# A change to a kernel

A Trainium2 kernel in raw Bass. Each change is traced through the code before it is run; then its result is given, and at the end why.

## The inputs

From the reference program:

~~~python
D_MODEL = 1024
BATCH = 1
SEQ = 256
DEPTH = 2
RMS_EPS = 1e-6
Q_BLOCK = 128
MLA_HEADS = 4
MLA_NOPE = 64
MLA_ROPE = 32
MLA_V = 64
MLA_Q_LORA = 256
MLA_KV_LORA = 128
MLA_WIDTH = MLA_HEADS * MLA_V
ROPE_THETA = 10000.0
GDN_HEADS = 4
GDN_DK = 128
GDN_DV = 128
GDN_CONV = 4
GDN_CHUNK = 64
GDN_WIDTH = GDN_HEADS * GDN_DV
MOBA_HEADS = 4
MOBA_DH = 64
MOBA_BLOCK = 256
MOBA_TOPK = 3
MOBA_WIDTH = MOBA_HEADS * MOBA_DH
T5_BUCKETS = 32
T5_MAX_DIST = 2048
MIX_WIDTH = MLA_WIDTH + GDN_WIDTH + MOBA_WIDTH
IN_SIZES = (
    MLA_Q_LORA, MLA_KV_LORA, MLA_ROPE, MLA_WIDTH,
    GDN_HEADS * GDN_DK, GDN_HEADS * GDN_DK, GDN_WIDTH, GDN_WIDTH,
    GDN_HEADS, GDN_HEADS,
    MOBA_WIDTH, MOBA_WIDTH, MOBA_WIDTH, MOBA_WIDTH,
)
IN_COLS = sum(IN_SIZES)
DEPTH_2 = 4
N_MIXERS = 3
PLE_DIM = 256
D_FF = 2816
EPS = 1e-6
HG_HEADS = 8
HG_DK = D_MODEL // HG_HEADS
HG_DV = D_MODEL // HG_HEADS
HG_CHUNK = 64
ML_HEADS = 4
ML_DQK = D_MODEL // 2 // ML_HEADS
ML_DV = D_MODEL // ML_HEADS
def setup_inputs(seed=0):
    out = dict(first_inputs(seed))
    for name, value in second_inputs(seed + 1).items():
        if name != "x":
            out[name + "_2"] = value
    return out
def setup_inputs(seed=0):
    import zlib
    import numpy as np
    out = dict(_drawn_inputs(seed))
    spreads = {}
    factors = {'norm_w': 3.719,
     'mla_q_norm': 8.0,
     'mla_kv_norm': 8.0,
     'gdn_norm_w': 6.54,
     'hg_lower_bounds_2': 2.766,
     'hg_g_norm_2': 4.325,
     'ml_norm_2': 7.71,
     'sw_q_norm_2': 8.0,
     'sw_k_norm_2': 8.0,
     'sw_sinks_2': 178.112}
    for name, (base, spread) in spreads.items():
        noise = np.random.default_rng([zlib.crc32(name.encode()), seed]).standard_normal(out[name].shape)
        drawn = base * np.exp(spread * noise) if base else spread * noise
        out[name] = __import__('jax').numpy.asarray(drawn.astype(out[name].dtype))
    for name, factor in factors.items():
        out[name] = (out[name] * factor).astype(out[name].dtype)
    return out
~~~

## The kernel

This version passes the check below. Parts that the changes do not touch are left out, as marked.

~~~python
import numpy as np
from contextlib import ExitStack
import concourse.bass as bass
from concourse import mybir
F32 = mybir.dt.float32
F32R = mybir.dt.float32r
ALU = mybir.AluOpType
ACT = mybir.ActivationFunctionType
AX = mybir.AxisListType
P = 128
S = 256
TT = S // P
# ... lines 13 to 37 left out
    def at(self, value):
        return self.sem, value
class Kernel:
# ... lines 41 to 45 left out
    def sb(self, name, shape, dt=F32):
        return self.ctx.enter_context(self.nc.sbuf_tensor(name, shape, dt))
# ... lines 48 to 114 left out
        self.at, self.parts = 0, {}
# ... lines 116 to 174 left out
    adds, at, late = k.adds, k.x_at, k.late
# ... lines 176 to 200 left out
class Inner:
# ... lines 202 to 213 left out
    def sum(self, pe):
# ... lines 215 to 217 left out
        for m in (0, 6, 7):
            for tt in range(TT):
                mm = pe.matmul(k.ps_sum[:, TT + tt:TT + tt + 1], self.squares[:, m, tt * P:(tt + 1) * P], k.ones[:, 0:1],
                               start=False, stop=(m == 7), skip_group_check=True)
        return mm
    def root(self, pool):
        k, step = self.k, self.k("inner_step")
        pool.tensor_tensor(k.inner_col[:, :], k.mean_sq[:, :], k.powers[:, 0:TT], ALU.pow).then_inc(*step.up())
        for a, b, op in ((k.inner_col, k.inner_col, ALU.mult), (k.outer_col, k.inner_sq, ALU.mult),
                         (k.outer_col, k.eps, ALU.add), (k.outer_col, k.powers[:, 0:TT], ALU.pow)):
# ... lines 228 to 230 left out
        return pool.tensor_tensor(k.rcol[:, :], k.outer_col[:, :], k.inner_col[:, :], ALU.mult)
    def turned(self, pe):
        k = self.k
        pe.wait_ge(*k("rstd_col").at(k.norms))
        pe.wait_ge(*k("rstd_ready").at(k.norms))
        for tt in range(TT):
            mm = pe.transpose(k.ps_sum[:, tt * P:(tt + 1) * P], k.inner_col[:, tt:tt + 1].to_broadcast([P, P]), k.ident)
        mm.then_inc(*k("inner_rows").up())
    def to_x(self, dve):
        k = self.k
        dve.wait_ge(*k("inner_rows").at(1))
        dve.tensor_copy(self.rows, k.ps_sum[:, 0:S]).then_inc(*k("inner_ready").up())
# ... lines 243 to 246 left out
def sum_squares(k, pe, n=None, summed=None):
# ... lines 248 to 252 left out
    for m in tiles:
        for tt in range(TT):
            mm = pe.matmul(k.ps_sum[:, tt:tt + 1], k.xn[:, m, tt * P:(tt + 1) * P], k.ones[:, 0:1],
# ... lines 256 to 259 left out
def root_in(k, act, n=None):
    n = n or k.norms
    act.wait_ge(*k("sum_sq_col").at(n))
    if k.inner:
        act.activation(k.inner_sq[:, :], k.ps_sum[:, TT:2 * TT], ACT.Copy, scale=1.0 / D)
    act.activation(k.mean_sq[:, :], k.ps_sum[:, 0:TT], ACT.Identity, scale=1.0 / D, bias=k.eps[:, 0:1])\
       .then_inc(k("mean_sq_col").sem, 1)
def spread_root(k, n=None):
    n = n or k.norms
    @k.block.gpsimd
    def _(pool):
# ... lines 271 to 273 left out
        else:
            ins = pool.tensor_tensor(k.rcol[:, :], k.mean_sq[:, :], k.powers[:, 0:TT], ALU.pow)
        ins.then_inc(k("rstd_col").sem, 1)
def rstd_rows(k, pe, n=None):
# ... lines 278 to 281 left out
    for tt in range(TT):
        mm = pe.transpose(k.ps_sum[:, tt * P:(tt + 1) * P], k.rcol[:, tt:tt + 1].to_broadcast([P, P]), k.ident)
    mm.then_inc(k("rstd_rows").sem, 1)
def take_rstd(k, dve, n=None):
    n = n or k.norms
    dve.wait_ge(*k("rstd_rows").at(n))
    dve.tensor_copy(k.rstd[:, :], k.ps_sum[:, 0:S]).then_inc(k("rstd_ready").sem, 1)
def ffn(k):
# ... lines 290 to 385 left out
    def _(dve):
        def tile(t, i):
# ... lines 388 to 390 left out
            if t == 0:
                take_rstd(k, dve)
                dve.wait_ge(*k("rstd_ready").at(k.norms))
            dve.wait_ge(k.chunk_done.sem, g + 2 + i * TURN)
            gu = k.ps_gu[t % 2][:, :].rearrange("p (n t) -> p n t", n=2)
            dve.tensor_tensor(gu, gu, k.rstd[:, :].unsqueeze(1).to_broadcast([P, 2, S]), ALU.mult).then_inc(sc.sem, 1)
# ... lines 397 to 414 left out
    k.used += 3 * FT
    k.late = ([k.used - 1 + AHEAD], [k.used - 2 + AHEAD, k.used - 1 + AHEAD])
    k.gu_read, k.slot = [hr.made()] * 2, 0
    residual(k, 0.5)
def residual(k, scale):
    xr = k("x_ready")
    before = xr.made()
    def add(dve, j):
        if j == 0:
            dve.wait_ge(*before)
        if j < KD // 2 - 1:
            dve.wait_ge(*bank_at[j])
        else:
            dve.wait_ge(*done)
        dve.scalar_tensor_tensor(out=k.x[:, 2 * j:2 * j + 2, :], in0=k.ps_acc[:, j, :].rearrange("p (m t) -> p m t", m=2),
                                 scalar=scale, in1=k.x[:, 2 * j:2 * j + 2, :],
                                 op0=ALU.mult, op1=ALU.add).then_inc(xr.sem, 1)
    bank_at = [k("acc_bank_done").made(KD // 2 - 2 - j) for j in range(KD // 2 - 1)]
    done = k.chunk_done.at(k.used)
    k.adds = add
    xr.n += KD // 2
    k.x_at = [xr.made(KD // 2 - 1 - m // 2) for m in range(KD)]
def split_p(k, layer):
    ph, pl = k("p_hi_ready"), k("p_lo_ready")
    @k.block.gpsimd
    def _(pool):
        pool.wait_ge(*k("p_loaded").made())
        if k.p_read:
            pool.wait_ge(*k.chunk_done.at(k.p_read))
        pool.tensor_copy(k.h_hi[:, 2:4, :], k.p_all[:, layer, :, :]).then_inc(*ph.up())
        pool.wait_ge(*ph.made())
        pool.tensor_tensor(k.h_lo[:, 2:4, :], k.p_all[:, layer, :, :], k.h_hi[:, 2:4, :], ALU.subtract).then_inc(*pl.up())
def ple(k, layer, next_gain):
    block = k.block
    c0 = k.used
    xr, pl = k("x_ready"), k("p_lo_ready")
    gate, prod = k("ple_gate_ready"), k("ple_gated")
    g0, r0 = gate.n, prod.n
    hi_at, lo_at, scaled = k.xn_hi_at, k.xn_lo_at, k("ple_scaled")
    z0, x0, x_at = scaled.n, xr.n, k.x_at
    xn_hi, xn_lo = k.xn_hi, k.xn_lo
    free = k.gu_read
    gc = lambda m: c0 + 2 + m
    p_hi, p_lo = k.h_hi[:, 2:4, :], k.h_lo[:, 2:4, :]
    out = lambda m: (k.ps_gu[0], k.ps_gu[1], k.ps_misc)[m % 3][:, 0:S]
    proj = lambda m: k.ps_acc[:, m // 2, (m % 2) * S:(m % 2 + 1) * S]
    n, summed = k.norms, k.summed
    nxt = None if next_gain is None else Norm(k, next_gain)
    xr.n += KD
    after = [xr.at(x0 + m + 1) for m in range(KD)]
    @block.tensor
    def _(pe):
        pe.wait_ge(*pl.made())
        for j in range(2):
            k.wait_chunk(pe, c0 + j)
        for m in range(KD):
            pe.wait_ge(*x_at[m])
            for j in range(2):
                mm = k.products(pe, proj(m), (c0 + j) % NS, m * P, P,
                                p_hi[:, j, :], p_lo[:, j, :], False, j == 1, start=(j == 0 and m % 2 == 0))
                if m == KD - 1:
                    mm.then_inc(k.chunk_done.sem, 1)
        for m in range(2):
            k.wait_chunk(pe, gc(m))
            pe.wait_ge(*free[m])
        for j in range(KD):
            pe.wait_ge(*hi_at[j])
            for m in range(2):
                k.with_hi(pe, out(m), gc(m) % NS, j * P, P, xn_hi[:, j, :], j == 0)
        sum_squares(k, pe, n, summed)
        for j in range(KD):
            pe.wait_ge(*lo_at[j])
            for m in range(2):
                mm = k.with_lo(pe, out(m), gc(m) % NS, j * P, P, xn_lo[:, j, :], j == KD - 1)
                if j == KD - 1:
                    mm.then_inc(k.chunk_done.sem, 1)
        rstd_rows(k, pe, n)
        for m in range(2, KD):
            k.wait_chunk(pe, gc(m))
            pe.wait_ge(*(gate.at(g0 + m - 2) if m > 2 else k("misc_free").made()))
# ... lines 495 to 500 stand in the diff
        act.preload_act_table(ACT.Sigmoid)
        for j in range(3):
            k.hi(act, c0 + j + AHEAD)
        root_in(k, act, n)
        for m in range(KD):
            if m < KD - 1:
                k.hi(act, c0 + 3 + m + AHEAD)
            act.wait_ge(*scaled.at(z0 + m + 1))
            if m >= 2:
                act.wait_ge(*prod.at(r0 + m - 1))
            act.activation(k.s[:, m % 2, :], out(m), ACT.Sigmoid).then_inc(*gate.up())
            if m and nxt:
                nxt.split_hi(act, m - 1, after[m - 1])
                nxt.square(act, m - 1, after[m - 1])
        if nxt:
            nxt.split_hi(act, KD - 1, after[KD - 1])
            nxt.square(act, KD - 1, after[KD - 1])
    spread_root(k, n)
    @block.vector
    def _(dve):
        for j in range(3):
            k.lo(dve, c0 + j + AHEAD)
        take_rstd(k, dve, n)
        dve.wait_ge(*k("rstd_ready").at(n))
        for m in range(KD):
            dve.wait_ge(*k.chunk_done.at(gc(m) + 1))
            dve.tensor_tensor(out(m), out(m), k.rstd[:, :], ALU.mult).then_inc(*scaled.up())
            if m < KD - 1:
                k.lo(dve, c0 + 3 + m + AHEAD)
            if m and nxt:
                nxt.split_lo(dve, m - 1)
            if nxt and m in (5, 7):
                nxt.fold_step(dve, m // 2 - 2)
            dve.wait_ge(*gate.at(g0 + m + 1))
            if m >= 2:
                dve.wait_ge(*after[m - 2])
            dve.tensor_tensor(k.h[:, m % 2, :], k.s[:, m % 2, :], proj(m), ALU.mult).then_inc(*prod.up())
            dve.wait_ge(*prod.at(r0 + m + 1))
            dve.tensor_tensor(k.x[:, m, :], k.x[:, m, :], k.h[:, m % 2, :], ALU.add).then_inc(xr.sem, 1)
        if nxt:
            nxt.split_lo(dve, KD - 1)
            nxt.fold_step(dve, 2)
    k.x_at = after
    k.used += 2 + KD
    k.p_read = c0 + 2
    k.gu_read, k.slot = [gate.at(g0 + KD - 1 + n) for n in range(2)], 0
    if nxt:
        nxt.made()
def load_p(k, io):
    @k.block.scalar
    def _(act):
        act.wait_ge(*k("logits_ready").made())
        act.dma_start(k.p_all[:, :, :, :], io["p"]).then_inc(*k("p_loaded").up_dma())
def setup(nc, ctx, io, n_chunks, n_vec, n_const=1):
    k = Kernel(nc, ctx, n_chunks)
    k.w_dram = io["w"]
    k.w_raw = k.sb("w_raw", [P, NR, CH])
    k.w_hi = k.sb("w_hi", [P, NS, CH], F32R)
    k.sb("low_apart", [P, LOW_APART])
    k.w_lo = k.sb("w_lo", [P, NS, CH], F32R)
    k.sb("x_apart", [P, X_APART])
    k.xh = [k.sb(f"xn_hi{b}", [P, KD, S], F32R) for b in range(2)]
    k.xl = [k.sb(f"xn_lo{b}", [P, KD, S], F32R) for b in range(2)]
    k.h_hi = k.sb("h_hi", [P, 4, S], F32R)
    k.h_lo = k.sb("h_lo", [P, 4, S], F32R)
    k.lat_hi, k.lat_lo = k.h_hi[:, 0:3, :], k.h_lo[:, 0:3, :]
    k.x = k.sb("x_res", [P, KD, S])
    k.xn = k.sb("xn", [P, KD, S])
    k.cur, k.read_until, k.p_read = 1, [0, 0], 0
    k.rstd = k.sb("rstd", [P, S])
    k.rcol = k.sb("rstd_columns", [P, TT])
    k.mean_sq = k.sb("mean_square_columns", [P, TT])
    k.powers = k.sb("powers", [P, 2 * TT])
    k.latent_col = k.sb("latent_columns", [P, 2 * TT])
    k.eps = k.sb("eps", [P, TT])
    k.inner_sq, k.inner_col, k.outer_col = (k.sb(n, [P, TT]) for n in ("inner_square_columns", "inner_columns", "outer_columns"))
    k.both_gains = k.sb("both_gains", [P, KD])
    k.inner = None
    k.norms = 0
    k.s = k.sb("silu", [P, 2, S])
# ... lines 581 to 599 left out
    k.ps_sum = ctx.enter_context(nc.psum_tensor("ps_sum", [P, 2 * S], F32))
# ... lines 601 to 639 left out
    at, squares = k.x_at, k("square_made")
# ... lines 641 to 678 left out
    at = sum(p.shape[1] for p in _parts)
# ... lines 680 to 683 left out
_const("ident", np.eye(P))
# ... lines 685 to 723 left out
def project(k, tiles, kt=KD, first=False, scaled=True, with_rstd=False, side=False, again=False, beside=None, before=None, banks=None, later=False, hi_done=False, within=None, alone=0):
# ... lines 725 to 730 left out
    def out(t):
# ... lines 732 to 735 left out
        return ((k.ps_sum, k.ps_misc) if side else k.ps_gu)[(b0 + t) % 2]
# ... lines 737 to 739 left out
    def reads(engine, eng, split):
        for t, (who, rows, width, work) in enumerate(tiles):
# ... lines 742 to 745 left out
            if t == 0 and with_rstd:
# ... lines 747 to 750 left out
                else:
                    take_rstd(k, eng)
                    eng.wait_ge(*k("rstd_ready").at(k.norms))
# ... lines 754 to 758 left out
            if engine == "dve" and who == "mul":
                if rows:
                    for tt in range(TT):
                        ins = eng.tensor_scalar(work[:, tt, :], ps[:, tt * P:tt * P + width], k.rcol[:, tt:tt + 1],
# ... lines 763 to 813 left out
        for tt in range(2):
# ... lines 815 to 878 left out
def project_rows(k, dst, cols, wide):
# ... lines 880 to 889 left out
    def _(pe):
# ... lines 891 to 894 left out
        for c in range(n):
            k.wait_chunk(pe, c0 + c)
            for i in range(per):
                j = c * per + i
                for tt in range(TT):
# ... lines 900 to 905 left out
    def _(dve):
# ... lines 907 to 909 left out
        for tt in range(TT):
            for h in range(cols // N):
                ins = dve.tensor_scalar(dst[:, tt, h * N:(h + 1) * N], out(tt, h), k.rcol[:, tt:tt + 1], None, ALU.mult)
# ... lines 913 to 920 left out
        self.at, self.begun, self.banks, self.left, self.c0 = {}, set(), None, [], None
# ... lines 922 to 937 left out
        self.at[pair] = k("xn_hi_ready").made(), None
# ... lines 939 to 946 left out
        self.at[pair] = hi_at, k("xn_lo_ready").made()
# ... lines 948 to 974 left out
        at = [pr.at(x0 + m + 1) for m in range(KD)]
# ... lines 976 to 1040 left out
class Attention:
# ... lines 1042 to 1104 left out
    def values(self, fill=((), (), ())):
# ... lines 1106 to 1109 left out
        for tq in range(2):
# ... lines 1111 to 1113 left out
            def _(dve):
# ... lines 1115 to 1120 left out
                dve.tensor_tensor(L, L, total.unsqueeze(2).to_broadcast([P, H, P * (tq + 1)]), ALU.mult)\
# ... lines 1122 to 1125 left out
            def _(pe):
# ... lines 1127 to 1135 left out
                for h in range(H):
                    for kt in range(tq + 1):
# ... lines 1138 to 1142 left out
                        mm = pe.transpose(out, L[:, h, kt * P:(kt + 1) * P], con(k, "ident"))
# ... lines 1144 to 1164 left out
        def _(pe):
# ... lines 1166 to 1168 left out
            for h in range(H):
                b = 64 * (h % 2)
                out = k.ps_sum[b:b + 64, (h // 2) * S:(h // 2 + 1) * S]
# ... lines 1172 to 1175 left out
        def _(eng):
            eng.wait_ge(*made("heads_ready"))
            heads = k.ps_sum[:, :].rearrange("p (m t) -> p m t", m=2)
# ... lines 1179 to 1185 left out
def t5_bias(k, io):
# ... lines 1187 to 1190 left out
    def _(pool):
# ... lines 1192 to 1194 left out
        pool.tensor_copy(rep.rearrange("p (h r) -> p h r", h=4), k.t5[0:33, :].unsqueeze(2).to_broadcast([33, 4, 32]))            .then_inc(*up("t5_rep"))
# ... lines 1196 to 1206 left out
    def _(pool):
        pool.wait_ge(*made("acc_read"))
        pool.dma_start(scratch.rearrange("h (r i) c -> (h r) i c", i=4), rows.unsqueeze(1).to_broadcast([P, 4, 2 * S]))\
# ... lines 1210 to 1219 left out
def first_layer(k, v, out, meanwhile=None, between=None):
# ... lines 1221 to 1224 left out
    buf, ident = k.arena.buf, con(k, "ident")
    at = lambda a, n, w=S: buf[:, a:a + n * w].rearrange("p (m t) -> p m t", m=n)
# ... lines 1227 to 1235 left out
    k.arena.parts.update(att_columns0=buf[:, 4192:4216], logit0_0=buf[:, 10128:10640], logit0_1=buf[:, 10640:11664],
                         pt0=buf[:, 11664:12688], pt1=buf[:, 12688:13200])
# ... lines 1238 to 1250 left out
    def bank(name):
# ... lines 1252 to 1257 left out
        return (k.ps_sum, k.ps_misc)[n], [k.side_read[n], heads] + [made(w) for w in ("misc_free", "sum_read")]
# ... lines 1259 to 1297 left out
        at = project(k, plain, beside=beside, before=before, banks=[bank(b) for b, _ in named], later=later,
                     hi_done=hi_done, within=within)
# ... lines 1300 to 1349 left out
    def _(pe):
# ... lines 1351 to 1355 left out
        for m in range(3):
            for tt in range(TT):
                n = 2 * (m // 2) + tt
                mm = pe.matmul(k.ps_sum[:, n:n + 1], sq[:, m, tt * P:(tt + 1) * P], k.ones[:, 0:1],
# ... lines 1360 to 1362 left out
        for tt in range(TT):
            mm = pe.transpose(k.ps_acc[:, 1, tt * P:(tt + 1) * P], misc[:, tt * P:(tt + 1) * P], ident)
        mm.then_inc(*up("misc_turned"))
    ba = k.ba[:, :].rearrange("p (t c) -> p t c", t=TT)
    @block.vector
    def _(dve):
        dve.wait_ge(*made("sum_sq_ready"))
        dve.tensor_scalar(roots[:, 0:2], k.ps_sum[:, 0:2], 1.0 / 256, EPS, ALU.mult, ALU.add)
        dve.tensor_scalar(roots[:, 2:4], k.ps_sum[:, 2:4], 1.0 / 128, EPS, ALU.mult, ALU.add)\
           .then_inc(*up("sum_read"))
        dve.wait_ge(*made("misc_turned"))
        dve.tensor_copy(ba, k.ps_acc[:, 1, 0:S].rearrange("p (t c) -> p t c", t=TT)[:, :, 0:8]).then_inc(*up("acc_read"))
    @block.gpsimd
    def _(pool):
# ... lines 1377 to 1379 left out
        pool.tensor_copy(rs.rearrange("p (n c) -> p n c", n=4), roots.unsqueeze(2).to_broadcast([P, 4, P]))\
# ... lines 1381 to 1386 left out
    def _(dve):
# ... lines 1388 to 1390 left out
        dve.tensor_tensor(view(aa), ba[:, :, 4:8], dt_bias.unsqueeze(1).to_broadcast([P, 2, 4]), ALU.add)\
# ... lines 1392 to 1411 left out
    def _(dve):
        dve.wait_ge(*k("latent_rows").at(k("latent_rows").n + 1))
        for m in range(3):
            ins = dve.scalar_tensor_tensor(out=sq[:, m, :], in0=cq[:, m, :], scalar=latent_gain[:, m:m + 1],
                                           in1=k.ps_sum[:, (m // 2) * S:(m // 2 + 1) * S], op0=ALU.mult, op1=ALU.mult)
# ... lines 1417 to 1419 left out
    def _(pe):
        pe.wait_ge(*made("latent_spread"))
        for n in range(4):
            mm = pe.transpose(k.ps_sum[:, n * P:(n + 1) * P], rs[:, n * P:(n + 1) * P], ident)
# ... lines 1424 to 1435 left out
    def _(dve):
# ... lines 1437 to 1442 left out
        dve.scalar_tensor_tensor(out=view(g), in0=view(g), scalar=-1.0, in1=g8[:, 8, 0:4].unsqueeze(1).to_broadcast([P, 2, 4]),
# ... lines 1444 to 1470 left out
        for tt in range(2):
# ... lines 1472 to 1490 left out
    def _(dve):
# ... lines 1492 to 1494 left out
        dve.tensor_tensor(qh[64:96, :, :], psq[64:96, :, :], cos.unsqueeze(1).to_broadcast([32, H, S]), ALU.mult)
        dve.tensor_tensor(t1[64:96, :, :], psq[96:128, :, :], sin.unsqueeze(1).to_broadcast([32, H, S]), ALU.mult)\
# ... lines 1497 to 1508 left out
    att = Attention(k, 0, lambda h, tq: qh[0:96, h, tq * P:(tq + 1) * P], lambda h, K: kh[0:96, h, 0:K],
                    lambda kt, h: v_mla[:, kt, h * 64:(h + 1) * 64], 96.0 ** -0.5,
                    lambda tq: con(k, "causal", P if tq == 0 else 0).unsqueeze(1).to_broadcast([P, H, P * (tq + 1)]),
# ... lines 1512 to 1595 left out
    def _(pe):
# ... lines 1597 to 1601 left out
        for n in range(G):
            mm = pe.matmul(at_bank(acc01, n), g[:, n:n + 1].to_broadcast([P, P]), con(k, "upper"), start=(n % 4 == 0),
                           stop=True, skip_group_check=True)
        mm.then_inc(*up("gate_rows_ready"))
        for n in range(G):
            mm = pe.matmul(at_bank(acc23, n), beta[:, n:n + 1].to_broadcast([P, P]), ident, start=(n % 4 == 0), stop=True,
# ... lines 1608 to 1610 left out
    def _(dve):
# ... lines 1612 to 1616 left out
        dve.tensor_tensor(four(ET), grow.rearrange("p (n c) -> p n c", c=P), gc.unsqueeze(2).to_broadcast([P, G, P]), ALU.min)
# ... lines 1618 to 1651 left out
    mask = lambda lv: con(k, "levels", lv * P, (lv + 1) * P).unsqueeze(1).to_broadcast([P, G, P])
# ... lines 1653 to 1671 left out
    def fill_second():
        silu_gate(mgate, moba_gate_at)
        @block.vector
        def _(dve):
# ... lines 1676 to 1679 left out
            for g in range(2):
                dve.tensor_tensor(half(Lm[0], g), half(LT, g), con(k, "levels", 0, P).unsqueeze(1).to_broadcast([P, 4, P]),
# ... lines 1682 to 1701 left out
    turned = [k.ps_sum[:, :], k.ps_misc[:, :]]
    turn = lambda n: turned[n // 4][:, (n % 4) * P:(n % 4 + 1) * P]
    h4s = lambda t: t.rearrange("p (h c) -> p h c", h=H)
    cols = lambda s, w: s.unsqueeze(2).to_broadcast([P, w, P])
# ... lines 1706 to 1710 left out
    eye = ident.unsqueeze(1).to_broadcast([P, 4, P])
    @block.tensor
    def _(pe):
        pe.wait_ge(*z_at)
        k.acc_free(pe)
        for g in range(2):
            pe.wait_ge(*lm_first.made(1 - g))
            for n in group(g):
                mm = pe.transpose(at_bank(acc23, n), four(Lm[0])[:, n, :], ident)
# ... lines 1720 to 1744 left out
    def beside_keys(pe):
# ... lines 1746 to 1749 left out
        for n in range(G):
            mm = pe.transpose(turn(n), tile(4, n), ident)
# ... lines 1752 to 1764 left out
    def mask_decays(dve):
        dve.tensor_tensor(four(ET), four(ET), con(k, "upper").unsqueeze(1).to_broadcast([P, G, P]), ALU.mult)\
# ... lines 1767 to 1775 left out
    def beside_values(pe):
        pe.wait_ge(*v_at)
        pe.wait_ge(*made("A_ready"))
        for n in range(G):
            mm = pe.transpose(turn(n), tile(8, n), ident)
# ... lines 1781 to 1788 left out
    for lv in range(1, LEVELS):
# ... lines 1790 to 1799 left out
        def _(pe):
            if lv == 1:
                pe.wait_ge(*made("L_ready"))
            for g in range(2):
                pe.wait_ge(*tr[g].made())
                if lv > 1:
                    for n in group(g):
                        mm = pe.transpose(at_bank(acc23, n), four(T)[:, n, :], ident)
# ... lines 1808 to 1891 left out
    out.place([(k.ps_sum, [made("rhs_ready")]), (k.ps_misc, [made("rhs_ready")])],
# ... lines 1893 to 2019 left out
    at = np.cumsum([0, 256, 128, 32, 256, 512, 512, 512, 512, 4, 4, 256, 256, 256, 256])
# ... lines 2021 to 2041 left out
def lower_bounds(k, raw):
# ... lines 2043 to 2047 left out
    def _(dve):
        dve.tensor_reduce(part(4), raw.rearrange("p (l m) -> p m l", l=4), AX.X, ALU.max).then_inc(*up("bounds_step"))
        dve.wait_ge(*made("bounds_step"))
        dve.tensor_tensor(e4.rearrange("p (l m) -> p l m", l=4), raw.rearrange("p (l m) -> p l m", l=4),
                          part(4).unsqueeze(1).to_broadcast([P, 4, KD]), ALU.subtract).then_inc(*up("bounds_step"))
# ... lines 2053 to 2074 left out
class Levels:
# ... lines 2076 to 2081 left out
        self.totals, at = [part(f)], g * CH
# ... lines 2083 to 2128 left out
    def update(self, lv):
# ... lines 2130 to 2134 left out
        first = t2[:, :, 0].unsqueeze(2).to_broadcast([P, N, s])
        second = t2[:, :, 1].unsqueeze(2).to_broadcast([P, N, s])
# ... lines 2137 to 2172 left out
    def merge_diagonal(self):
        k, cp = self.k, self.k("level_copied")
        ident = con(k, "ident").unsqueeze(1).to_broadcast([P, 4, P])
        @k.block.vector
        def _(dve):
            for tile in range(2):
# ... lines 2179 to 2181 left out
                dve.tensor_tensor(dst, self.square(ps), ident, ALU.mult).then_inc(*cp.up())
# ... lines 2183 to 2185 left out
        z, zn, at = self.operands[lv]
        self.score(lv, lambda h: self.head(z, 0, h), lambda h: self.head(z, 1, h), at)
        self.rotation["z_read"][zn] = self.product[lv][2]
    def merge(self, lv):
        k, cp = self.k, self.k("level_copied")
        _, ps, at = self.product[lv]
        mask = con(k, "levels", lv * P, (lv + 1) * P).bitcast(I32).unsqueeze(1).to_broadcast([P, 4, P])
# ... lines 2193 to 2205 left out
        _, ps, at = self.product["across"]
# ... lines 2207 to 2212 left out
    def turn(self):
# ... lines 2214 to 2216 left out
        def _(pe):
            pe.wait_ge(*self.copied)
            pe.wait_ge(*free)
            for h in range(4):
                mm = pe.transpose(ps[:, h * P:(h + 1) * P], self.at0[:, self.heads.start + h, 0:P], k.ident)
            mm.then_inc(*k("level_scores").up())
        self.product["turned"] = n, ps, k("level_scores").made()
    def finish(self):
        k, cp = self.k, self.k("level_copied")
        _, ps, at = self.product["turned"]
        above = con(k, "causal", 0, P).bitcast(I32).unsqueeze(1).to_broadcast([P, 4, P])
        upper = con(k, "upper").unsqueeze(1).to_broadcast([P, 4, P])
# ... lines 2229 to 2237 left out
def hgrn(k, g_norm, lb, out):
# ... lines 2239 to 2249 left out
    both = lambda ps: ps[:, 0:S].rearrange("p (t c) -> p t c", t=2)
# ... lines 2251 to 2284 left out
    def value_rows(c):
        half, j0 = c // 4, c % 4 * 2
        bank = lambda tt: k.ps_gu[tt][:, :] if half else k.ps_acc[:, 2 + tt, :]
        c0 = k.used
        @block.tensor
        def _(pe):
# ... lines 2291 to 2294 left out
            for i in range(2):
                for tt in range(TT):
# ... lines 2297 to 2301 left out
        def _(dve):
            k.lo_for(dve, c0)
            if c % 4 == 3:
                dve.wait_ge(*k.chunk_done.at(c0 + 1))
                dve.wait_ge(*L[half].q_at)
                for tt in range(TT):
                    ins = dve.tensor_scalar(rows[:, half, tt, :], bank(tt), k.rcol[:, tt:tt + 1], None, ALU.mult)
# ... lines 2309 to 2454 left out
    side = [[k.side_read[n]] + [made(w) for w in ("misc_free", "y_ready", "sum_read", "rstd_ready")] for n in range(2)]
# ... lines 2456 to 2461 left out
    g4 = gate_tile(4, k.ps_sum, side[0])
# ... lines 2463 to 2475 left out
    g6 = gate_tile(6, k.ps_sum, [g4])
# ... lines 2477 to 2498 left out
def mlstm(k, b_if, norm_g, out):
# ... lines 2500 to 2524 left out
    side = [k.side_read[n] for n in range(2)] + [made(w) for w in ("misc_free", "y_ready", "sum_read", "rstd_ready")]
    gates_read = k("product_read_dve").at(k("product_read_dve").n + 1)
    def turn_gates(pe):
# ... lines 2528 to 2530 left out
        for tt in range(TT):
            mm = pe.transpose(k.ps_misc[:, tt * P:(tt + 1) * P], den[:, tt * P:(tt + 1) * P], k.ident)
        mm.then_inc(turned.sem, 1)
    def gate_steps(eng, engine, t, read):
        if engine == "dve":
            if t == 1:
                eng.wait_ge(*turned.at(1))
                eng.tensor_tensor(gates[:, 0:2, :], k.ps_misc[:, 0:S].rearrange("p (t c) -> p t c", t=TT)[:, :, 0:8],
                                  b_if.unsqueeze(1).to_broadcast([P, 2, 8]), ALU.add).then_inc(step.sem, 1)
# ... lines 2540 to 2579 left out
    def _(pe):
        pe.wait_ge(*made("misc_free"))
        k.acc_free(pe)
        for base, col in ((0, rc), (2, fc)):
            for h in range(H):
                for tt in range(TT):
                    c = (h % 2) * S + tt * P
                    mm = pe.transpose(k.ps_acc[:, base + h // 2, c:c + P],
                                      col[:, 4 * tt + h:4 * tt + h + 1].to_broadcast([P, P]), k.ident)
# ... lines 2589 to 2610 left out
    def mask(dve):
# ... lines 2612 to 2614 left out
        for d in (diag0, diag1):
            ins = dve.tensor_tensor(d, d, upper.unsqueeze(1).to_broadcast([P, H, P]), ALU.mult)
# ... lines 2617 to 2623 left out
    def value_rows(c, then=None):
        half, j0 = c // 4, c % 4 * 2
        bank = lambda tt: k.ps_acc[:, 2 + tt, :] if half else (k.ps_sum, k.ps_misc)[tt][:, :]
# ... lines 2627 to 2631 left out
        def _(pe):
# ... lines 2633 to 2637 left out
            for i in range(2):
                for tt in range(TT):
# ... lines 2640 to 2644 left out
        def _(dve):
# ... lines 2646 to 2648 left out
            if c % 4 == 3:
                dve.wait_ge(*k.chunk_done.at(c0 + 1))
                for tt in range(TT):
                    ins = dve.tensor_scalar(v[:, half, tt, :], bank(tt), k.rcol[:, tt:tt + 1], None, ALU.mult)
# ... lines 2653 to 2669 left out
    sum_at = project(k, [sigmoid(2)], banks=[(k.ps_sum, [first_values_at])])[0]
# ... lines 2671 to 2786 left out
    g4 = gate_tile(4, k.ps_sum, sum_at)
# ... lines 2788 to 2805 left out
    g6 = gate_tile(6, k.ps_sum, g4, hi_done=True, later=True)
# ... lines 2807 to 2820 left out
class Window:
    def __init__(self, k, g, q, kz, v, slopes, sink):
# ... lines 2823 to 2832 left out
        self.side = [squares(k.ps_acc[:, 3, :]), squares(k.ps_sum[:, :]), squares(k.ps_misc[:, :])]
# ... lines 2834 to 2883 left out
    def normal(self, tq):
# ... lines 2885 to 2888 left out
        def _(dve):
# ... lines 2890 to 2894 left out
            dve.tensor_tensor(L, L, total.unsqueeze(2).to_broadcast([P, 4, P * (tq + 1)]), ALU.mult)\
               .then_inc(*k("turn_ready").up())
        self.turn_at[tq] = k("turn_ready").made()
    def turn(self, tq, *waits):
        k, L = self.k, self.logit[tq]
        @k.block.tensor
        def _(pe):
# ... lines 2902 to 2904 left out
            for kt in range(tq + 1):
                for h in range(4):
                    mm = pe.transpose(self.side[tq + kt][:, h, :], L[:, h, kt * P:(kt + 1) * P], k.ident)
# ... lines 2908 to 2943 left out
def swa(k, gains, sinks, out):
# ... lines 2945 to 2983 left out
        ps, at = sum_at[m]
# ... lines 2985 to 3033 left out
    side = [k.side_read[n] for n in range(2)] + [made(w) for w in ("misc_free", "y_ready", "sum_read", "rstd_ready")]
# ... lines 3035 to 3037 left out
    sums(0, k.ps_sum[:, :], side)
# ... lines 3039 to 3164 left out
    at = out.finish((3,))
# ... lines 3166 to 3199 left out
def build(nc, io, out, n_chunks):
    with ExitStack() as ctx:
        k = setup(nc, ctx, io, n_chunks, N_VEC, N_CONST_1)
        k.ident = con(k, "ident")
        start(k, io)
        at = [0]
# ... lines 3206 to 3285 left out
~~~

## The check

Each version is built for the chip and then run in the instruction-level simulator with its race detector on. The run must end, and the outputs must be finite and agree with the reference within bounds. A version can fail by a data race, a semaphore race, a deadlock, NaN or inf, wrong values, a read of memory that it has not written, or a refusal by the build. The simulator fills memory that was never written with NaN and refuses most reads of bytes that still belong to an earlier tile.

## Change 1, to the kernel above

~~~diff
--- before.py
+++ after.py
@@ -495,6 +495,10 @@
             for j in range(KD):
                 mm = k.products(pe, out(m), gc(m) % NS, j * P, P,
                                 xn_hi[:, j, :], xn_lo[:, j, :], j == 0, j == KD - 1)
+                if m == 2 and j == 4:
+                    for tt in range(TT):
+                        pe.transpose(k.ps_sum[:, S + tt * P:S + (tt + 1) * P], k.rcol[:, tt:tt + 1].to_broadcast([P, P]),
+                                     k.ident)
             mm.then_inc(k.chunk_done.sem, 1)
     @block.scalar
     def _(act):
~~~

### Trace

1. There is one hunk, in `ple`'s tensor block, inside the loop over m = 2..7 and j = 0..7. At m == 2, j == 4, after the product for that j, two PE transposes (tt = 0, 1) write `k.ps_sum[:, 256:384]` and `[:, 384:512]`. They read `k.rcol[:, tt:tt+1]` broadcast to [P, P], and `k.ident`. No wait and no increment is added.

2. Legality. `ps_sum` is `[P, 2 * S]` F32, which is 512 words or 2048 bytes per partition, so exactly one bank. Each output is 128 columns and the last ends at 512, in bounds. The operand form is that of `rstd_rows`: `pe.transpose(..., k.rcol[:, tt:tt + 1].to_broadcast([P, P]), k.ident)`. The output is in PSUM and the inputs are in SBUF, F32. Nothing here is illegal for the PE.

3. Is `rcol` written before the read? `spread_root` has the pool write it and increment `rstd_col`. The wait at the head of `rstd_rows` is left out, but `rstd_rows` reads the same two columns earlier on the same PE queue, so the new read adds no earlier first use. The next overwrite of `rcol` follows the next norm's `mean_sq`, which follows that norm's sum matmuls, later on the PE queue. Per the Trainium skill's TensorE page matmuls complete in program order, so the new reads are done by then.

4. Do the transposes disturb the group open at m == 2? `out(2)` is `k.ps_misc[:, 0:S]`, since 2 % 3 = 2. The new output is in `ps_sum`, another bank. Any has_written clearing stays in the `ps_sum` bank, so the partial sum for j = 0..4 in `ps_misc` survives and j = 5..7 accumulate onto it.

5. Do the values in `ps_sum` matter? The preceding tenants are the sum columns 0:2 (and 2:4 with `inner`), read by `root_in` before `rcol` exists, and then the rstd rows in 0:256. The DVE takes those with `dve.tensor_copy(k.rstd[:, :], k.ps_sum[:, 0:S])`. Columns 256:512 have no printed reader in `ple`, so the data of the copy is not overwritten. Wrong values do not follow from the bytes alone.

6. Is the DVE copy ordered with the new PE write? Both touch the same bank and all quadrants. The PSUM page of the Trainium skill says a PE write and a VectorE read on one bank × quadrant collide even at disjoint columns, and that guards must go by bank. Producer side: `rstd_rows` ends in `mm.then_inc(k("rstd_rows").sem, 1)`, and that releases the DVE. The DVE signals the end of its read with `rstd_ready`.

7. PE waits after `rstd_rows`, by hand. For m = 2: `k.wait_chunk(pe, gc(2))`, chunk c0+4, then the conditional gives `k("misc_free").made()`, because `m > 2` is false. No `rstd_ready` and no `gate`. `made()` names increments already planned before this point, and no printed line of `ple` increments `misc_free`. Then come five products and the new transposes.
For m = 3 the wait is `gate.at(g0 + 1)`: the ACT gate 0 follows `scaled` at z0+1, which follows the DVE's `rstd_ready` wait. A write there would be ordered; for m = 7 `gate.at(g0 + 5)` also covers it. The insertion falls in the one trip without that cover.

8. Could `wait_chunk(gc(2))` supply the order through the DVE's `lo`? Before `take_rstd` the DVE runs `k.lo(dve, c0 + j + AHEAD)` for j = 0..2, up to chunk c0+2+AHEAD. Chunk c0+4 is made by then, in that loop or earlier, when AHEAD ≥ 2; with AHEAD = 1 it would be made at m = 0 after the copy, by `k.lo(dve, c0 + 3 + m + AHEAD)`, and would close the gap. AHEAD is in left-out lines. The PE needs c0+3 before `rstd_rows`, so AHEAD is at least 1. The kernel works with pairs of chunks held together, which makes 2 or more the natural reading, but the printed lines do not prove it.
ACT's `hi` has the same shape and runs before `root_in`, giving no cover either for AHEAD ≥ 2.

9. Remaining places. Later phases write `ps_sum` from the PE behind these transposes in queue order, and their readers wait on those later writes. No semaphore count changes, so neither a deadlock nor a semaphore race arises.

10. Weighing. The one serious finding is the unordered pair: PE transposes into the `ps_sum` bank at m = 2, against the DVE copy of `ps_sum[:, 0:S]` in `take_rstd`. It depends on AHEAD ≥ 2 and on the check treating the bank as the unit. Roughly fifteen matmuls usually separate the two in time, but that is not an order. The forecast is a bank-level data race.

Verdict before the run: it fails with a data race (chance of passing: 24 in 100).

### Result

The version failed with a data race.

~~~text
PsumBankConflict: PSUM bank conflict (core 0): DVE READ(ps_sum) and the earlier PE WRITE(ps_sum) both use PSUM bank 6, partitions 0-31, and nothing orders them: the earlier instruction is PE instruction #6820 and engine DVE is only synchronized with PE instructions through #6803.
Prior Instruction I-10964 :  PE Matmult out=[dt.float32@ps_sum_set+384:[[512, 128], [1, 128]]] in=[dt.float32@const_set:[[2560, 128], [1, 128]], dt.float32@rstd_columns_set+1:[[2, 128], [0, 128]]] start_tensor_calc=True stop_tensor_calc=True is_transpose=True tile_size=(128, 128) tile_position=(0, 0) 
Current Instruction I-11207 : DVE TensorCopy wait:S[rstd_rows]>=6 out=[dt.float32@rstd_set:[[256, 128], [1, 256]]] in=[dt.float32@ps_sum_set:[[512, 128], [1, 256]]]  update:S[rstd_ready]++1
~~~

## Trying a fix

Steps 6, 7 and 10 found it: I-10964, PE #6820, is the tt = 1 transpose at `ps_sum_set+384`; I-11207 is `take_rstd`'s copy, ordered only through PE #6803. Both use bank 6. The PE must wait for `rstd_ready` at `n` before these transposes.

~~~diff
--- before.py
+++ after.py
@@ -497,4 +497,5 @@
                                 xn_hi[:, j, :], xn_lo[:, j, :], j == 0, j == KD - 1)
                 if m == 2 and j == 4:
+                    pe.wait_ge(*k("rstd_ready").at(n))
                     for tt in range(TT):
                         pe.transpose(k.ps_sum[:, S + tt * P:S + (tt + 1) * P], k.rcol[:, tt:tt + 1].to_broadcast([P, P]),
~~~

The DVE copy of `ps_sum` increments `rstd_ready` to `n`, so the wait puts both transposes after it. That copy needs `rstd_rows`, already issued, and DVE `lo` work that likely needs only finished chunks, so a deadlock is unlikely. The next increment follows later PE work, so the count is safe. What remains is a hidden conflict with a later user of the bank in left-out lines, a small risk. Chance of passing: 92 in 100.

The patched version passed the check.

The run confirms the missing order and shows no deadlock; the patched version was not run on a chip. The patch cures the fault and keeps both transposes. It gives up the PE's freedom to pass that point of trip m = 2 before the DVE copy ends. The cause's "must wait for `rstd_ready`" is too strong: `gate.at(g0 + 1)` would also order the pair, later. The forecast on `lo` guessed at left-out lines.

## Why change 1 failed

The deciding rule is order by bank and quadrant rather than by address; it is in the Trainium skill's PSUM page and in the message. Before the change no printed PE line of `ple` wrote `ps_sum` after `rstd_rows`, and the `gate` waits of m = 3..7 stood ahead of later phases. On a chip (not run) the page says overlapping accesses raise `PSUM_COLLISION` and the reader mostly gets wrong data.

The trace in hindsight. The forecast of a failure by data race was right. Steps 6 and 7 decided it: the bank-wide rule, and m = 2 as the one trip of that loop whose wait is `misc_free` rather than a `gate` value. "Roughly fifteen matmuls" fits the message if each of the five `products` is likely three matmuls: #6803 plus 15 plus 2 is #6820. Step 8 rested on the left-out value of `AHEAD` and guessed 2 or more. The result settles that doubt, since neither `wait_chunk` nor `misc_free` supplied the order. It also settles that the checker counts disjoint columns of one bank as a conflict. The patched version passed with one added wait.

To carry over. When a PE write is added to a PSUM bank that another engine has just been released to read, find a wait ahead of the write on the PE queue that is met only after that read has completed, directly or through other engines. Disjoint columns do not help, though disjoint quadrants do, and a wait that other trips have may be missing in the first.
